# A change to a kernel

A Trainium2 kernel in raw Bass. Each change is traced through the code before it is run; then its result is given, and at the end why.

## The inputs

From the reference program:

~~~python
D_MODEL = 1024
BATCH = 1
SEQ = 256
DEPTH = 2
EPS = 1e-6
ROPE_THETA = 500000.0
Q_BLOCK = 128
D_FF = 2816
NEG_BIG = -1e30
FORCE_SCORE = 1e9
A_HEADS = 6
A_Q_RANK = 192
A_KV_RANK = 128
A_NOPE = 64
A_ROPE = 32
A_V = 64
B_HEADS = 6
B_KV_GROUPS = 2
B_HPG = B_HEADS // B_KV_GROUPS
B_DH = 64
B_ROT = B_DH // 4
CMP_LEN = 32
CMP_STRIDE = 16
SLC_LEN = 64
SLC_TOPN = 16
WINDOW = 512
C_HEADS = 4
C_DH = 32
C_ROT = C_DH // 4
MIX_WIDTH = A_HEADS * A_V + B_HEADS * B_DH + C_HEADS * 2 * C_DH
A_COLS = A_Q_RANK + A_KV_RANK + A_ROPE
B_COLS = B_HEADS * B_DH + 6 * B_KV_GROUPS * B_DH + 3 * B_HEADS
C_COLS = 3 * C_HEADS * 2 * C_DH
IN_COLS = A_COLS + B_COLS + C_COLS
DEPTH_2 = 1
D_MIX = 2 * D_MODEL
D_SSD = D_MIX // 2
D_SC = D_MIX - D_SSD
SSD_HEADDIM = 64
SSD_HEADS = D_SSD // SSD_HEADDIM
SSD_GROUPS = 4
SSD_HPG = SSD_HEADS // SSD_GROUPS
SSD_STATE = 128
SSD_CONV = 4
D_XBC = D_SSD + 2 * SSD_GROUPS * SSD_STATE
CHUNK = 128
SC_GROUPS = 16
SC_CONV = 3
N_META = 16
TOP_K = 2
def setup_inputs(seed=0):
    out = dict(first_inputs(seed))
    for name, value in second_inputs(seed + 1).items():
        if name != "x":
            out[name + "_2"] = value
    return out
def setup_inputs(seed=0):
    import zlib
    import numpy as np
    out = dict(_drawn_inputs(seed))
    spreads = {}
    factors = {'mla_q_norm': 6.252,
     'mla_kv_norm': 6.299,
     'nsa_pe_k': 5.56,
     'diff_sub_norm': 3.485,
     'ssd_conv_b_2': 2.965,
     'ssd_norm_2': 3.706,
     'sc_norm_2': 3.328,
     'norm_ffn_2': 3.145,
     'router_group_b_2': 4.363,
     'router_expert_b_2': 4.185,
     'norm_final_2': 2.833}
    for name, (base, spread) in spreads.items():
        noise = np.random.default_rng([zlib.crc32(name.encode()), seed]).standard_normal(out[name].shape)
        drawn = base * np.exp(spread * noise) if base else spread * noise
        out[name] = jnp.asarray(drawn.astype(out[name].dtype))
    for name, factor in factors.items():
        out[name] = (out[name] * factor).astype(out[name].dtype)
    return out
~~~

## The kernel

This version passes the check below. Parts that the changes do not touch are left out, as marked.

~~~python
from contextlib import ExitStack
import numpy as np
import concourse.bass as bass
from concourse import mybir
F32 = mybir.dt.float32
F32R = mybir.dt.float32r
BF16 = mybir.dt.bfloat16
I32 = mybir.dt.int32
ALU = mybir.AluOpType
ACT = mybir.ActivationFunctionType
AX = mybir.AxisListType.X
P = 128
D = 1024
KT = D // P
T = 256
META = 16
TT = T + META
FF = 2816
EPS = 1e-6
NEG = -1e30
UNIT = 2048
STEPS = FF // 256
# ... lines 23 to 49 left out
K_ID = _take(128)
# ... lines 51 to 62 left out
K_IOTA = _take(128)
K_IOTAC = _take(1)
# ... lines 65 to 98 left out
        self.sem, self.names, self.next = sem, list(names), 0
    def inc(self, name):
        assert self.names[self.next % len(self.names)] == name, (name, self.names[self.next % len(self.names)])
        self.next += 1
        return 1
    def at(self, name, round_=0):
        return round_ * len(self.names) + (self.names.index(name) + 1)
def build(nc, a, out):
    ctx = ExitStack()
    with ctx:
        def sb(name, shape, dt=F32):
            return ctx.enter_context(nc.sbuf_tensor(name, shape, dt))
        def sem(name):
            return ctx.enter_context(nc.semaphore(name))
# ... lines 113 to 119 stand in the diff
        STD = sb("STD", [P, TT])
        RSTD = sb("RSTD", [P, TT])
# ... lines 122 to 125 left out
        K = sb("K", [P, K_COLS])
        GC = sb("GC", [P, 96])
        CW = sb("CW", [P, 104])
        eps = sb("eps", [P, 1])
# ... lines 130 to 138 left out
        RSC = sb("RSC", [P, 2])
        MSS = sb("MSS", [P, 4])
        YS = sb("YS", [P, 2, 12])
# ... lines 142 to 147 left out
        psum = ctx.enter_context(nc.psum_tensor("psum", [P, 8, 512], F32))
        parts = {"one": arena, "two": arena, "moe": arena}
        def own(part, name, shape, dt=F32):
            size = 4
            for s in shape[1:]:
                size *= s
            if dt == BF16:
                size //= 2
            t = nc.alloc_sbuf_tensor_at(name, shape, dt, offset=parts[part])
            parts[part] += (size + 31) // 32 * 32
            return t
# ... lines 159 to 190 left out
        MX = own("one", "MX", [P, 4, 3])
        SUMS = own("one", "SUMS", [P, HEADS, 2])
# ... lines 193 to 236 left out
        DTX = own("two", "DTX", [P, 8, 48])
# ... lines 238 to 247 left out
        YSC = TMP[:, :, :].rearrange("p k t -> p (k t)")[:, 0:KT * T].rearrange("p (k t) -> p k t", k=KT)
        parts["moe"] = XS_AT
        RT = own("moe", "RT", [P, 2, 128])
        PX = own("moe", "PX", [P, 32])
# ... lines 252 to 261 stand in the diff
        GAINL = own("moe", "GAINL", [P, D])
        WRG = own("moe", "WRG", [P, KT, 20])
        assert parts["moe"] <= RAW_AT
        parts["moe"] = RAW_AT
        raw_x = raw + [own("moe", f"unit_raw{i}", [P, UNIT]) for i in range(3, 8)]
# ... lines 267 to 280 stand in the diff
        unit_used = sem("unit_used")
        consts_in = sem("consts_in")
# ... lines 283 to 304 left out
        SM = Marks(start_dve, ["zeros", "angles"])
        residual = sem("hybrid_residual")
# ... lines 307 to 314 stand in the diff
        query_swapped = sem("rotary_query_swapped")
        keys_copied = sem("rotary_keys_copied")
        stacks_in = [sem(f"stacks_in_{n}") for n in "kv"]
        G_BANK, U_BANK, G_BANK_1, U_BANK_1 = 4, 5, 7, 6
        def used(g, c):
            return 3 * g + (c + 4)
# ... lines 321 to 325 left out
        def split_high(act, g, c, w=UNIT):
            s = c % 3
            act.wait_ge(unit_loaded[s], 64 * g + 64 * (c // 3 + 1))
            act.wait_ge(unit_used, 3 * g + (c + 1))
            act.activation(high[s][:, 0:w], raw[s][:, 0:w], ACT.Copy).then_inc(unit_high, 1)
        def split_low(dve, g, c, w=UNIT):
            s = c % 3
            dve.wait_ge(unit_high, 3 * g + (c + 1))
            dve.tensor_tensor(low[s][:, 0:w], raw[s][:, 0:w], high[s][:, 0:w].bitcast(F32),
                              ALU.subtract).then_inc(unit_low, 1)
# ... lines 336 to 345 left out
        def late_fold(dve, i):
# ... lines 347 to 351 left out
            dve.tensor_tensor(TMP[:, 0, SEQ], TMP[:, 0, SEQ], TMP[:, 1, SEQ], ALU.add).then_inc(summed, 1)
        def late_norm_pe(pe, i):
            pe.wait_ge(consts_in, 32)
            pe.wait_ge(summed, i + 1)
            pe.matmul(psum[:, 6, SEQ], K[:, K_ONE], TMP[:, 0, SEQ], start=True, stop=True).then_inc(stat, 1)
        def late_norm_act(act, i, gain, u=U1, unit=None):
# ... lines 358 to 364 left out
            for half in range(2):
                k = slice(4 * half, 4 * half + 4)
                act.activation(TMP[:, k, SEQ], X[:, k, SEQ], ACT.Square).then_inc(squares, 1)
        def late_std_act(act, i):
            act.wait_ge(stat, i + 1)
            act.activation(STD[:, SEQ], psum[:, 6, SEQ], ACT.Sqrt, scale=1.0 / D, bias=eps[:, :]).then_inc(std, 1)
# ... lines 371 to 383 left out
        def mlp_sp(sp, l, g, c0, wg, wu, wd, small=False):
# ... lines 385 to 405 left out
        def mlp_pe(pe, f, i, g, c0, u=U1):
            def projection(bank, g_, c, first, norm=False):
# ... lines 408 to 418 left out
                mm.then_inc(unit_used, 1)
            def down(g_, c, it, first, last=False):
# ... lines 421 to 431 left out
                mm.then_inc(unit_used, 1)
# ... lines 433 to 447 left out
        def mlp_act(act, f, i, g, c0, trig=False):
            def silu_step(g_, c, it):
                act.wait_ge(gate_scaled, f * STEPS + it + 1)
                act.activation(SG[:, :, 0:T], SG[:, :, 0:T], ACT.Silu).then_inc(silu, 1)
            def high_step(it, dst=HH):
                act.wait_ge(h_ready, f * STEPS + it + 1)
                act.activation(dst[:, :, 0:T], H[:, :, 0:T], ACT.Copy).then_inc(h_high, 1)
# ... lines 455 to 478 left out
            last = STEPS - 1
# ... lines 480 to 484 left out
        def mlp_dve(dve, f, i, g, c0, vectors=False):
# ... lines 486 to 532 left out
            last = STEPS - 1
# ... lines 534 to 619 left out
        def small_loads(sp, l, group):
# ... lines 621 to 623 left out
            with nc.allow_non_contiguous_dma(reason="small vectors"):
# ... lines 625 to 644 left out
                first, last = ((0, 3), (3, 4), (4, 5), (5, len(transfers)))[group]
# ... lines 646 to 648 left out
        def mixer_sp(sp, l, g):
            rows = bass.ds(l * D, D)
            def cols(c, n):
# ... lines 652 to 990 left out
        def mixer_act(act, l, g):
            def high_of(n):
                split_high(act, g, C1 + n, UNIT if n < PROJ_UNITS else OUT_WIDTH[n - PROJ_UNITS] if n < PROJ_UNITS + OUT_UNITS else UNIT)
            def weights(h):
                act.wait_ge(DM.sem, DM.at(f"m{h}", l))
                for t, (c0, c1) in enumerate(((0, P), (P, 3 * P))):
                    ins = act.activation(PROB[:, h % 4, c0:c1], PROB[:, h % 4, c0:c1], ACT.Exp, bias=MX[:, h % 4, t:t + 1],
                                         scale=-1.0, accum_out=SUMS[:, h, t:t + 1])
# ... lines 999 to 1002 left out
            def token_values(j, mark, col):
                act.wait_ge(unit_used, used(g, C1 + j))
                for t in range(2):
                    ins = act.activation(VB[:, t, col:col + 256], psum[:, PROJ_BANK[j], t * 256:t * 256 + 256], ACT.Copy,
                                         scale=RSC[:, t:t + 1])
# ... lines 1008 to 1127 left out
        def mixer_dve(dve, l, g, i):
# ... lines 1129 to 1141 left out
            def maxima(h):
# ... lines 1143 to 1145 left out
                for t, (c0, c1, m0) in enumerate(((0, P, K_MASK.start), (P, 3 * P, K_ZERO.start))):
                    ins = dve.tensor_tensor_reduce(out=PROB[:, h % 4, c0:c1], in0=psum[:, b, c0:c1], in1=K[:, m0:K_MASK.stop],
                                                   scale=-head_of(h)[4], scalar=3e38, op0=ALU.add, op1=ALU.min,
                                                   accum_out=MX[:, h % 4, t:t + 1])
# ... lines 1150 to 1379 left out
            for j in range(4):
                if j < 3:
                    dve.wait_ge(PM.sem, PM.at(f"x{j}", l))
                else:
                    dve.wait_ge(unit_used, used(g, C3 - 1))
# ... lines 1385 to 1410 left out
        G2 = BLOCK1_UNITS // 3
        ZU, XU, SU, WU, EU = 0, 4, 12, 24, 32
        N6 = 3 * LAYERS
        W_ORDER = (4, 5, 6, 7, 0, 1, 2, 3)
# ... lines 1415 to 1421 stand in the diff
                   + ["gc0", "xs7", "tok0", "decays", "sq0", "gc1", "tok1", "lt10", "lt11", "lt12", "lt13", "sc_std0", "sq1",
                      "sch0", "gc2", "sc_std1", "ystd1", "tok2", "sq2", "sch1", "uhy1", "gc3", "lt20", "lt21", "lt22", "lt23",
                      "sc_std2", "sq3", "sc_std3", "ystd2", "sch2", "sch3", "uhy2"]
                   + ["xt0", "ss0", "ss1", "ss", "u_std", "xt1", "g_exp"])
        EM = Marks(sem("hybrid_dve"), ["m_r", "wdt_l", "rs", "u0", "u1", "rs_t", "ul0", "ul1", "rstd0"]
# ... lines 1427 to 1430 left out
                   + ["ss_sum", "group", "position", "plan", "g_sub", "comb"])
# ... lines 1432 to 1437 left out
        def banks(pair):
# ... lines 1439 to 1468 left out
        def hybrid_pe(pe):
            def z_unit(c):
# ... lines 1471 to 1473 left out
                for i in range(8):
                    n, kk = (i % 2, i // 2) if half == 0 else (i // 4, i % 4)
# ... lines 1476 to 1484 left out
                mm.then_inc(unit_used, 1)
# ... lines 1486 to 1506 left out
            def wide_unit(c, dst):
# ... lines 1508 to 1516 left out
                mm.then_inc(unit_used, 1)
# ... lines 1518 to 1668 left out
            def turned(k):
                pe.wait_ge(residual, k // 2 + 1)
                for n in range(2):
                    part, c0 = (0, k * P) if k < 4 else (1, (k - 4) * P) if k < 6 else (0, (k - 6) * P)
# ... lines 1673 to 1681 left out
                    mm.then_inc(QM.sem, QM.inc("logits"))
# ... lines 1683 to 1723 left out
        def hybrid_act(act):
# ... lines 1725 to 1759 left out
            for j in range(8):
                act.wait_ge(unit_used, used(G2, XU + j))
                for m in range(2):
                    ins = act.activation(XS[:, 2 * j + m, :], psum[:, bank_of(j) + m, 0:TT], ACT.Copy,
                                         scale=CW[:, 48 + 2 * j + m:49 + 2 * j + m])
# ... lines 1765 to 1786 left out
            def decay_exp(n, gq):
                act.wait_ge(QM.sem, QM.at(f"l{n}{gq}"))
                for r in range(4):
                    h = gq * 4 + r
                    ins = act.activation(MT[:, h, :], psum[:, L_B[n][gq], r * P:(r + 1) * P], ACT.Exp,
                                         bias=DTX[:, 3, n * 16 + h:n * 16 + h + 1])
                ins.then_inc(BM.sem, BM.inc(f"lt{n}{gq}"))
            def y_std(n):
# ... lines 1795 to 1798 left out
                for gq in range(4):
                    act.activation(XDT[:, gq * 256:gq * 256 + 256], YTOK[:, gq * 256:gq * 256 + 256], ACT.Square,
                                   accum_out=YS[:, n - 1, gq:gq + 1])
# ... lines 1802 to 1804 left out
            def y_high(n):
# ... lines 1806 to 1893 left out
        def hybrid_dve(dve):
# ... lines 1895 to 2006 left out
            for i in range(12):
# ... lines 2008 to 2036 left out
                else:
                    if i == 8:
                        scaled_tokens(2)
                    dve.wait_ge(unit_used, used(G2, c))
                    dve.tensor_tensor(YSC[:, 2 * j:2 * j + 2, :], CV[:, :, SEQ], two(psum[:, pair, :]), ALU.mult).then_inc(EM.sem, EM.inc(f"sc{j}"))
                    if i == 2:
                        dve.wait_ge(QM.sem, QM.at("s0"))
                        dve.tensor_copy(by_bank(STATE), heads(psum[:, banks(STATE_B[0]), :])).then_inc(EM.sem, EM.inc("state0"))
# ... lines 2045 to 2092 left out
            for j in range(4):
                if j < 3:
                    dve.wait_ge(QM.sem, QM.at(f"out{j}"))
                else:
                    expert_low(dve, G2, 0)
                    dve.wait_ge(unit_used, used(G2, WU + 7))
# ... lines 2099 to 2156 left out
        GROUPS, PER_GROUP = 4, 4
        PASS_UNITS = 6 * PER_GROUP
# ... lines 2159 to 2162 left out
        selected = sem("expert_selected")
        gathered = sem("expert_gathered")
        ug_high = sem("expert_ug_high")
# ... lines 2166 to 2179 stand in the diff
        hl4 = HL[:, :, :].rearrange("p m t -> p (m t)")[:, 0:DE].rearrange("p (m s) -> p m s", m=4)
        def halves(ap):
            return ap.rearrange("p (b f) -> p b f", b=2)
        def last_h(j, more):
            return (hh4, hl4) if more or j < 3 else (UH[:, 0:4, 0:P], UL[:, 0:4, 0:P])
        def unit_of(j, kind, u):
            if kind < 2:
                return (4 if j else 0) + 6 * max(j - 1, 0) + 2 * kind + u
            return (8 + 6 * j if j < 3 else 22) + u
# ... lines 2189 to 2200 left out
        def expert_high(act, q, g, e, free=None):
            act.wait_ge(raw_loaded[(e + 3) % RAWS], 48 * q + 16 * (e // RAWS + 1))
            act.wait_ge(unit_used, 3 * g + (EU + e) if free is None else free)
            act.activation(high_x[e % SPLITS][:, :], raw_x[(e + 3) % RAWS][:, :], ACT.Copy).then_inc(unit_high, 1)
        def expert_low(dve, g, e):
            dve.wait_ge(unit_high, 3 * g + (EU + e + 1))
            dve.tensor_tensor(low_x[e % SPLITS][:, :], raw_x[(e + 3) % RAWS][:, :], high_x[e % SPLITS][:, :].bitcast(F32),
                              ALU.subtract).then_inc(unit_low, 1)
# ... lines 2209 to 2219 left out
        def first_loads_sp(sp):
            sp.wait_ge(ssd_over, 1)
            sp.dma_start(GAINL[:, :], a["norm_final_2"].to_broadcast([P, D])).then_inc(gains_in, 16)
            for unit in list(expert_order())[0:5]:
                expert_load(sp, 0, *unit)
        def expert_sp(sp):
            order = list(expert_order())
            def load_some(q, group, units):
                g = G2 + q * (PASS_UNITS // 3)
                for unit in units:
                    sp.wait_ge(unit_low, 3 * g + (EU + unit_of(*unit) - RAWS + 4))
# ... lines 2231 to 2243 left out
        def router_pe(pe):
# ... lines 2245 to 2252 left out
            pe.matmul(psum[:, 2, 8:12], one_b[:, :], OH[:, 0, :], start=False, stop=False, skip_group_check=True)
            pe.matmul(psum[:, 2, 8:12], one_b[:, :], OH[:, 1, :], start=False, stop=True, skip_group_check=True)\
# ... lines 2255 to 2264 stand in the diff
        def router_act(act):
            expert_high(act, 0, G2, 0, used(G2, EU - 2))
            act.wait_ge(QM.sem, QM.at("x_t0"))
            for n in range(2):
                ins = act.activation(XTK[:, n, 0:512], psum[:, 4 + 2 * n, :], ACT.Copy)
            ins.then_inc(BM.sem, BM.inc("xt0"))
            for n in range(2):
                ins = act.activation((sg_flat, h_flat)[n], psum[:, 4 + 2 * n, :], ACT.Square, accum_out=SS[:, n, 0:1])
            ins.then_inc(BM.sem, BM.inc("ss0"))
            hh_flat, hl_flat = (t.rearrange("p m s -> p (m s)") for t in (hh4, hl4))
            act.wait_ge(QM.sem, QM.at("x_t1"))
# ... lines 2276 to 2278 left out
            act.wait_ge(QM.sem, QM.at("x_t2"))
            act.activation(hh_flat[:, 0:256], psum[:, 4, 0:256], ACT.Square, accum_out=SS[:, 0, 2:3]).then_inc(BM.sem, BM.inc("ss"))
            act.wait_ge(EM.sem, EM.at("ss_sum"))
            act.activation(RS[:, 2:4], RS[:, 0:2], ACT.Sqrt, scale=1.0 / D, bias=eps[:, :]).then_inc(BM.sem, BM.inc("u_std"))
            for n in range(2):
                act.activation(XTK[:, n, 512:768], psum[:, 5 + 2 * n, 0:256], ACT.Copy)
            act.activation(XTK[:, 0, 768:D], psum[:, 4, 0:256], ACT.Copy).then_inc(BM.sem, BM.inc("xt1"))
# ... lines 2286 to 2289 left out
            act.activation(RT[:, :, 24:32], RT[:, :, 24:32], ACT.Exp).then_inc(BM.sem, BM.inc("g_exp"))
            expert_high(act, 0, G2, 3)
            expert_high(act, 0, G2, 4)
        def router_dve(dve):
            def c(n, m=None):
                return RT[:, :, n:(n + 1 if m is None else m)]
            def wide(n):
                return c(n).to_broadcast([P, 2, 4])
            dve.wait_ge(BM.sem, BM.at("ss1"))
            dve.tensor_tensor(RS[:, 0:2], SS[:, :, 0], SS[:, :, 1], ALU.add)
            dve.wait_ge(QM.sem, QM.at("x_t2"))
# ... lines 2301 to 2306 left out
            dve.tensor_tensor(RS[:, 0:2], RS[:, 0:2], SS[:, :, 2], ALU.add).then_inc(EM.sem, EM.inc("ss_sum"))
            dve.wait_ge(BM.sem, BM.at("u_std"))
            dve.wait_ge(QM.sem, QM.at("logits"))
# ... lines 2310 to 2321 left out
            dve.tensor_tensor(OH[:, :, :], c(28, 32), wide(22), ALU.is_equal).then_inc(EM.sem, EM.inc("group"))
# ... lines 2323 to 2330 left out
            dve.wait_ge(QM.sem, QM.at("counts"))
# ... lines 2332 to 2339 left out
            dve.tensor_tensor(POS0[:, :], RT[:, :, 101], RT[:, :, 104], ALU.add).then_inc(EM.sem, EM.inc("position"))
# ... lines 2341 to 2360 left out
            dve.tensor_tensor(c(28, 32), c(56, 60), wide(60), ALU.subtract).then_inc(EM.sem, EM.inc("g_sub"))
# ... lines 2362 to 2382 left out
            dve.drain()
            dve.tensor_tensor(c(118), c(116), c(117), ALU.mult)
# ... lines 2385 to 2404 stand in the diff
                    for n in range(2):
                        mm = pe.matmul(psum[:, GATHER_B[half], kk * P:kk * P + P], XTK[:, n, k * P:k * P + P], SEL[:, n, :],
                                       start=(kk == 0 and n == 0), stop=(n == 1), skip_group_check=True)
# ... lines 2408 to 2451 stand in the diff
                        pe.wait_ge(ug_low, 2 * q + (u + 1))
                    pe.wait_ge(unit_low, 3 * g + (EU + e + 4))
                    for kk in range(4):
                        k = 4 * u + kk
                        w = slice(kk * 512, kk * 512 + 512)
                        pe.matmul(psum[:, bank, :], UH[:, k, 0:P], high_x[s][:, w], start=(k == 0), stop=False)
                        pe.matmul(psum[:, bank, :], UL[:, k, 0:P], high_x[s][:, w], start=False, stop=False)
                        mm = pe.matmul(psum[:, bank, :], UH[:, k, 0:P], low_x[s][:, w], start=False, stop=(k == KT - 1))
                    mm.then_inc(unit_used, 1)
# ... lines 2461 to 2465 left out
            def down(g, j, q, more):
                pe.wait_ge(h_low, (4 * q + (EB + j)) + 1)
                hh, hl = last_h(j, more)
                for u in range(2):
# ... lines 2470 to 2473 left out
                    pe.wait_ge(unit_low, 3 * g + (EU + e + 4))
                    for half in range(2):
                        dst = psum[:, Y_B + half, :]
                        for kk in range(2):
                            m = 2 * u + kk
                            first, final = j == 0 and m == 0, j == 3 and m == 3
                            w = slice(kk * D + half * 512, kk * D + half * 512 + 512)
                            pe.matmul(dst, hh[:, m, :], high_x[s][:, w], start=first, stop=False, skip_group_check=True)
                            pe.matmul(dst, hl[:, m, :], high_x[s][:, w], start=False, stop=False, skip_group_check=True)
                            mm = pe.matmul(dst, hh[:, m, :], low_x[s][:, w], start=False, stop=final, skip_group_check=True)
# ... lines 2484 to 2513 stand in the diff
                act.activation(last_h(j, more)[0], psum[:, T_B, :].rearrange("p (m s) -> p m s", m=4), ACT.Copy).then_inc(h_high, 1)
            def silu_step(j, q, g):
                if j:
# ... lines 2517 to 2527 stand in the diff
                    for d in range(1 if j == 1 else 0, 4):
# ... lines 2529 to 2547 stand in the diff
            one_pass(0, True, first=True)
            with act.Fori(1, last) as q:
# ... lines 2550 to 2560 stand in the diff
                hh, hl = last_h(j, more)
                dve.tensor_tensor(hl, psum[:, T_B, :].rearrange("p (m s) -> p m s", m=4), hh.bitcast(F32), ALU.subtract)\
                   .then_inc(h_low, 1)
# ... lines 2564 to 2581 stand in the diff
                        expert_low(dve, g, base)
                        expert_low(dve, g, base + 1)
                        product(g, j - 1, q)
# ... lines 2585 to 2613 stand in the diff
            one_pass(0, True, first=True)
# ... lines 2615 to 2635 stand in the diff
        PI_2 = float(np.float32(round((TWO_PI - PI_1) * 2 ** 20) / 2 ** 20))
# ... lines 2637 to 2641 left out
        def start_sp(sp):
            sp.dma_start(K[:, K_INV], a["constants"][:, K_INV]).then_inc(angles_in, 16)
            sp.dma_start(POS_I[:, :], a["positions"].to_broadcast([P, T])).then_inc(angles_in, 16)
            sp.dma_start(K[:, K_ID], a["constants"][:, K_ID]).then_inc(identity_in, 16)
# ... lines 2646 to 2657 left out
        def start_pe_program(pe):
            pe.nop().then_inc(unit_used, 3)
# ... lines 2660 to 2671 left out
        def start_act_program(act):
# ... lines 2673 to 2683 left out
            for j in range(2):
                act.activation(X[:, 2 * j:2 * j + 2, SEQ], two(psum[:, 1 + j, :]), ACT.Copy).then_inc(x_ready, 1)
            split_high(act, 0, 0)
            for part in (slice(K_ID.stop, K_INV.start), slice(K_INV.stop, K_COLS)):
                act.dma_start(K[:, part], a["constants"][:, part]).then_inc(consts_in, 16)
            act.wait_ge(start_pe, 3)
            act.activation(GC[:, 0:88], psum[:, 0, 0:88], ACT.Copy)
            act.activation(CW[:, :], psum[:, 0, P:P + 104], ACT.Copy).then_inc(start_act, 1)
# ... lines 2692 to 2733 left out
        def _(sp):
# ... lines 2735 to 2739 left out
                mlp_sp(sp, l, g, C3, a["ffn2_wg"], a["ffn2_wu"], a["ffn2_wd"])
# ... lines 2741 to 2752 stand in the diff
            for l in range(LAYERS):
# ... lines 2754 to 2802 left out
        def _(pool):
            pool.wait_ge(consts_in, 32)
# ... lines 2805 to 2810 stand in the diff
TILED = ("ffn1_norm", "mix_norm", "ffn2_norm", "norm_mix_2", "norm_ffn_2", "ssd_norm_2",
# ... lines 2812 to 2847 left out
~~~

## The check

Each version is built for the chip and then run in the instruction-level simulator with its race detector on. The run must end, and the outputs must be finite and agree with the reference within bounds. A version can fail by a data race, a semaphore race, a deadlock, NaN or inf, wrong values, a read of memory that it has not written, or a refusal by the build. The simulator fills memory that was never written with NaN and refuses most reads of bytes that still belong to an earlier tile.

## Change 1, to the kernel above

~~~diff
--- before.py
+++ after.py
@@ -113,7 +113,9 @@
         raw = [sb(f"unit_raw{i}", [P, UNIT]) for i in range(3)]
         high = [sb(f"unit_high{i}", [P, UNIT], F32R) for i in range(3)]
         low = [sb(f"unit_low{i}", [P, UNIT], F32R) for i in range(3)]
+        X_AT = nc.sbuf_base if not callable(nc.sbuf_base) else nc.sbuf_base()
         X = sb("X", [P, KT, TT])
+        TMP_AT = nc.sbuf_base if not callable(nc.sbuf_base) else nc.sbuf_base()
         TMP = sb("TMP", [P, KT, TT])
         UH = sb("UH", [P, KT, TT], F32R)
         UL = sb("UL", [P, KT, TT], F32R)
@@ -252,10 +254,13 @@
         PLAN = own("moe", "PLAN", [P, 4], I32)
         POS0 = own("moe", "POS0", [P, 2])
         POSQ = own("moe", "POSQ", [P, 2])
-        POSB = own("moe", "POSB", [P, T])
         SEL = own("moe", "SEL", [P, 2, P])
-        SELT = own("moe", "SELT", [P, T], F32R)
-        WSLOT = own("moe", "WSLOT", [P, 4])
+        ONE_HOT = own("moe", "ONE_HOT", [P, 2, P], F32R)
+        WSLOT = own("moe", "WSLOT", [P, 6])
+        ROWS = own("moe", "ROWS", [P, 2], I32)
+        SSQ = own("moe", "SSQ", [P, 2])
+        YBIAS = own("moe", "YBIAS", [P, 1])
+        YSTD = own("moe", "YSTD", [P, 2])
         OH = own("moe", "OH", [P, 2, 4], BF16)
         SS = own("moe", "SS", [P, 2, 3])
         RS = own("moe", "RS", [P, 4])
@@ -267,14 +272,15 @@
         assert parts["moe"] <= parts["two"]
         parts["moe"] = arena
         XTK = own("moe", "XTK", [P, 2, D])
-        YTH = own("moe", "YTH", [P, D], F32R)
-        YTL = own("moe", "YTL", [P, D], F32R)
+        XSLOT = own("moe", "XSLOT", [P, D])
+        USLOT = own("moe", "USLOT", [P, D])
         assert parts["moe"] <= YH_AT
         parts["moe"] = YH_AT
         high_x = high + [own("moe", "unit_high3", [P, UNIT], F32R)]
         low_x = low + [own("moe", "unit_low3", [P, UNIT], F32R)]
         assert parts["moe"] <= XS_AT
-        OTOK = TMP[:, :, :].rearrange("p k t -> p (k t)")[:, 0:2 * D].rearrange("p (t d) -> p t d", t=2)
+        XTH = nc.alloc_sbuf_tensor_at("XTH", [P, 2, D], F32R, offset=X_AT)
+        XTL = nc.alloc_sbuf_tensor_at("XTL", [P, 2, D], F32R, offset=TMP_AT)
         unit_loaded = [sem(f"unit_loaded{i}") for i in range(3)]
         unit_high = sem("unit_high_ready")
         unit_low = sem("unit_low_ready")
@@ -307,8 +313,6 @@
         ssd_over = sem("hybrid_scan_over")
         gains_in = sem("gain_rows_in")
         raw_loaded = [sem(f"expert_raw_loaded{i}") for i in range(8)]
-        out_ready = sem("out_ready")
-        out_done = sem("out_done")
         mixer_free = sem("mixer_free")
         swapped = [sem(f"rotary_swapped{n}") for n in range(5)]
         key_swapped = sem("rotary_key_swapped")
@@ -1415,7 +1419,7 @@
         QM = Marks(sem("hybrid_pe"), ["stat", "sum0", "meta_t", "rs_t", "dt_t", "dt", "tok0", "cum", "s0", "tok1", "l10", "l11", "l12",
                                       "sc_stat0", "l13", "y1", "s1", "sc_stat1", "tok2", "f1", "l20", "l21", "l22", "l23", "sc_stat2",
                                       "y2", "sc_stat3", "f2", "out0", "out1", "out2",
-                                      "x_t0", "x_t1", "x_t2", "logits", "counts", "position_b"])
+                                      "x_t0", "x_t1", "x_t2", "logits", "counts"])
         BM = Marks(sem("hybrid_act"), ["m_std", "wdt_h", "std", "m_n", "uh0", "uh1", "z0", "std0", "xg", "z1"]
                    + [x for j in range(8) for x in [f"x{j}"] + (["dtt"] if j == 0 else [f"xs{j - 1}"])
                       + (["dt_exp", "a_exp"] if j == 4 else [])]
@@ -2166,14 +2170,27 @@
         ug_low = sem("expert_ug_low")
         w_gathered = sem("expert_w_gathered")
         y_half = sem("expert_y_half_done")
-        y_high = sem("expert_y_high")
-        y_low = sem("expert_y_low")
-        scattered = sem("expert_scattered")
-        added = sem("expert_added")
-        final_sq = sem("final_squares")
+        one_hot = sem("expert_one_hot")
+        x_high = sem("expert_tokens_high")
+        x_low = sem("expert_tokens_low")
+        tok_gathered = sem("expert_rows_gathered")
+        slot_info = sem("expert_slot_info")
+        u_slot = sem("expert_rows_scaled")
+        slot_copied = sem("expert_rows_copied")
+        y_added = sem("expert_rows_added")
+        row_sq = sem("expert_row_squares")
+        row_bias = sem("expert_row_bias")
+        row_std = sem("expert_row_std")
+        rows_ready = sem("expert_rows_ready")
+        index_ready = sem("expert_row_index")
+        extra_ready = sem("expert_extra_index")
+        last_index = sem("expert_last_index")
+        last_rows = sem("expert_last_rows")
+        rows_out = sem("expert_rows_out")
         G_B, U_B, Y_B, T_B, W_B = 0, 1, 2, 4, 7
         GATHER_B = (5, 6)
-        SCATTER_B = (2, 5)
+        TURN_B = (7, 1)
+        NOBODY = 4096
         h_flat = H[:, :, :].rearrange("p m t -> p (m t)")[:, 0:DE]
         sg_flat = SG[:, :, :].rearrange("p m t -> p (m t)")[:, 0:DE]
         hh4 = HH[:, :, :].rearrange("p m t -> p (m t)")[:, 0:DE].rearrange("p (m s) -> p m s", m=4)
@@ -2255,10 +2272,6 @@
               .then_inc(QM.sem, QM.inc("counts"))
             unread_products(5)
             pe.wait_ge(EM.sem, EM.at("position"))
-            for n in range(2):
-                mm = pe.matmul(psum[:, 3, n * P:n * P + P], POS0[:, n:n + 1].to_broadcast([P, P]), K[:, K_ID],
-                               start=(n == 0), stop=True, skip_group_check=True)
-            mm.then_inc(QM.sem, QM.inc("position_b"))
             pe.wait_ge(BM.sem, BM.at("xt1"))
             gather_pe(pe, 0)
             unread_products(5)
@@ -2385,20 +2398,27 @@
             dve.drain()
             dve.reciprocal(c(118), c(118))
             dve.drain()
-            dve.tensor_tensor(RT[:, :, 119], RT[:, :, 118], RS[:, 2:4], ALU.mult)
-            dve.drain()
-            dve.tensor_tensor(c(92, 96), c(112, 116), wide(119), ALU.mult).then_inc(EM.sem, EM.inc("comb"))
-            dve.wait_ge(QM.sem, QM.at("position_b"))
-            dve.tensor_copy(POSB[:, :], psum[:, 3, 0:T])
+            dve.tensor_copy(RT[:, :, 120], RS[:, 0:2])
+            for n in range(2):
+                dve.tensor_scalar(RT[:, n, 121:122], K[:, K_IOTAC], float(n * P - NOBODY), None, ALU.add)
+            dve.tensor_tensor(c(122, 126), c(112, 116), wide(118), ALU.mult).then_inc(EM.sem, EM.inc("comb"))
+            one_hot_of(dve, POS0)
         def select(dve):
             dve.drain()
             for n in range(2):
                 ins = dve.tensor_scalar(SEL[:, n, :], K[:, K_IOTA], POSQ[:, n:n + 1], RS[:, n:n + 1], ALU.is_equal, ALU.mult)
             ins.then_inc(selected, 1)
-            dve.drain()
+        def one_hot_of(dve, positions):
+            for n in range(2):
+                ins = dve.tensor_scalar(ONE_HOT[:, n, :], K[:, K_IOTA], positions[:, n:n + 1], None, ALU.is_equal)
+            ins.then_inc(one_hot, 1)
+        def next_one_hot(dve, q):
+            dve.wait_ge(tok_gathered, 2 * q + 2)
             dve.tensor_scalar(POSQ[:, :], POSQ[:, :], float(P), None, ALU.subtract)
+            dve.drain()
+            one_hot_of(dve, POSQ)
         def gather_pe(pe, q):
-            pe.wait_ge(selected, q + 1)
+            pe.wait_ge(selected, 1)
             for half in range(2):
                 for kk in range(4):
                     k = 4 * half + kk
@@ -2408,44 +2428,56 @@
                 mm.then_inc(gathered, 1)
         def ffn_gain(k):
             return GC[:, 64 + k:65 + k]
-        def evacuate_act(act, q):
+        def evacuate_act(act, q, banks=(5, 6)):
             for half in range(2):
                 act.wait_ge(gathered, 2 * q + (half + 1))
                 for kk in range(4):
                     k = 4 * half + kk
-                    ins = act.activation(UH[:, k, 0:P], psum[:, GATHER_B[half], kk * P:kk * P + P], ACT.Copy, scale=ffn_gain(k))
+                    ins = act.activation(UH[:, k, 0:P], psum[:, banks[half], kk * P:kk * P + P], ACT.Copy, scale=ffn_gain(k))
                 ins.then_inc(ug_high, 1)
-        def evacuate_dve(dve, q):
+        def evacuate_dve(dve, q, banks=(5, 6)):
             for half in range(2):
                 dve.wait_ge(ug_high, 2 * q + (half + 1))
                 for kk in range(4):
                     k = 4 * half + kk
-                    ins = dve.scalar_tensor_tensor(out=UL[:, k, 0:P], in0=psum[:, GATHER_B[half], kk * P:kk * P + P], scalar=ffn_gain(k),
+                    ins = dve.scalar_tensor_tensor(out=UL[:, k, 0:P], in0=psum[:, banks[half], kk * P:kk * P + P], scalar=ffn_gain(k),
                                                    in1=UH[:, k, 0:P].bitcast(F32), op0=ALU.mult, op1=ALU.subtract)
                 ins.then_inc(ug_low, 1)
-        def scatter_pe(pe, q):
+        def rows_pe(pe, q, first=False):
+            pe.wait_ge(one_hot, q + 1)
+            if first:
+                pe.wait_ge(x_low, 2)
+            else:
+                pe.wait_ge(slot_copied, q)
             for half in range(2):
-                pe.wait_ge(y_low, 2 * q + (half - 1))
                 for n in range(2):
-                    for part, y in enumerate((YTH, YTL)):
-                        mm = pe.matmul(psum[:, SCATTER_B[n] + half, :], SELT[:, n * P:n * P + P], y[:, half * 512:half * 512 + 512],
-                                       start=(part == 0), stop=(part == 1), skip_group_check=True)
-                    mm.then_inc(scattered, 1)
-        def add_dve(dve, q, n):
-            dve.wait_ge(scattered, 4 * q + (n - 1))
-            return dve.tensor_tensor(halves(XTK[:, n, :]), psum[:, SCATTER_B[n]:SCATTER_B[n] + 2, :], halves(XTK[:, n, :]), ALU.add)
+                    for part, x in enumerate((XTH, XTL)):
+                        mm = pe.matmul(psum[:, GATHER_B[half], :], ONE_HOT[:, n, :], x[:, n, half * 512:half * 512 + 512],
+                                       start=(n == 0 and part == 0), stop=(n == 1 and part == 1), skip_group_check=True)
+                mm.then_inc(tok_gathered, 1)
+        def turn_pe(pe, q):
+            for half in range(2):
+                pe.wait_ge(u_slot, 2 * q + (half - 1))
+                for kk in range(4):
+                    k = 4 * half + kk
+                    mm = pe.transpose(psum[:, TURN_B[half], kk * P:kk * P + P], USLOT[:, k * P:k * P + P], K[:, K_ID])
+                mm.then_inc(gathered, 1)
         def expert_pe(pe):
             pe.wait_ge(EM.sem, EM.at("plan"))
             last = (GROUPS - 1) + pe.value_load(PLAN[0:1, 0:1], min_val=0, max_val=1)
-            def slot_weights():
-                pe.wait_ge(EM.sem, EM.at("comb"))
+            def slot_weights(q):
+                if q is None:
+                    pe.wait_ge(EM.sem, EM.at("comb"))
+                    pe.wait_ge(one_hot, 1)
+                else:
+                    pe.wait_ge(one_hot, q + 1)
                 for n in range(2):
-                    mm = pe.matmul(psum[:, W_B, 0:4], SEL[:, n, :], RT[:, n, 92:96], start=(n == 0), stop=(n == 1))
+                    mm = pe.matmul(psum[:, W_B, 0:6], ONE_HOT[:, n, :].bitcast(F32), RT[:, n, 120:126], start=(n == 0), stop=(n == 1))
                 mm.then_inc(w_gathered, 1)
             def projection(bank, g, j, kind, q, first=False):
                 for u in range(2):
                     if first and j == 1 and kind == 0 and u == 1:
-                        slot_weights()
+                        slot_weights(None)
                     e = unit_of(j, kind, u)
                     s = e % SPLITS
                     if e < 2:
@@ -2484,30 +2516,31 @@
                         if j == 3 and u == 1 and half == 0:
                             mm.then_inc(y_half, 1)
                     mm.then_inc(unit_used, 1)
+                    if j == 3 and u == 0 and more:
+                        turn_pe(pe, q + 1)
             def one_pass(q, more, first=False):
                 g = G2 + 8 * q
                 projection(G_B, g, 0, 0, q)
                 projection(U_B, g, 0, 1, q)
-                if not first:
-                    slot_weights()
-                    scatter_pe(pe, q)
                 for j in range(1, PER_GROUP):
                     pe.wait_ge(silu, 4 * q + (EB + j))
                     projection(G_B, g, j, 0, q, first)
                     transposes(j - 1, q)
                     projection(U_B, g, j, 1, q)
                     if j == 1 and not first:
-                        pe.wait_ge(added, 2 * q)
+                        pe.wait_ge(y_added, 2 * q)
+                    if j == 2 and first:
+                        rows_pe(pe, 0, True)
                     down(g, j - 1, q, more)
                 if more:
                     transposes(3, q)
-                    gather_pe(pe, q + 1)
+                    slot_weights(q + 1)
+                    rows_pe(pe, q + 1)
                 down(g, 3, q, more)
             one_pass(0, True, first=True)
             with pe.Fori(1, last) as q:
                 one_pass(q, True)
             one_pass(last, False)
-            scatter_pe(pe, last + 1)
         def expert_act(act):
             def high_step(j, q, more):
                 act.wait_ge(h_trans, 4 * q + (j + 1))
@@ -2517,11 +2550,24 @@
                     act.wait_ge(h_ready, 4 * q + (EB + j))
                 act.wait_ge(unit_used, used(g, EU + unit_of(j, 0, 1)))
                 act.activation(sg_flat, psum[:, G_B, :], ACT.Silu).then_inc(silu, 1)
+            def row_std_of(q):
+                for half in range(2):
+                    cols = slice(half * 512, half * 512 + 512)
+                    act.wait_ge(y_added, 2 * q + (half + 1))
+                    ins = act.activation(USLOT[:, cols], XSLOT[:, cols], ACT.Square, accum_out=SSQ[:, half:half + 1])
+                    if half == 0:
+                        ins.then_inc(row_sq, 1)
+                act.drain()
+                act.wait_ge(row_bias, q + 1)
+                act.activation(YSTD[:, 0:1], SSQ[:, 1:2], ACT.Sqrt, scale=1.0 / D, bias=YBIAS[:, :]).then_inc(row_std, 1)
             act.wait_ge(EM.sem, EM.at("plan"))
             last = (GROUPS - 1) + act.value_load(PLAN[0:1, 0:1], min_val=0, max_val=1)
             def one_pass(q, more, first=False):
                 g = G2 + 8 * q
                 act.activation(STD[:, 0:1], eps[:, :], ACT.Silu)
+                if first:
+                    for n in range(2):
+                        act.activation(XTH[:, n, :], XTK[:, n, :], ACT.Copy).then_inc(x_high, 1)
                 silu_step(0, q, g)
                 for j in range(1, PER_GROUP):
                     base = unit_of(j, 0, 0)
@@ -2529,19 +2575,28 @@
                         expert_high(act, q, g, base + d)
                     high_step(j - 1, q, more)
                     silu_step(j, q, g)
+                    if j == 1 and not first:
+                        row_std_of(q - 1)
+                        act.activation(STD[:, 0:1], eps[:, :], ACT.Silu)
+                    if j == 3:
+                        if not first:
+                            act.wait_ge(rows_out, 16 * q if more else 64)
+                        act.wait_ge(tok_gathered, 2 * q + 2)
+                        act.activation(halves(XSLOT[:, :]), psum[:, GATHER_B[0]:GATHER_B[1] + 1, :], ACT.Copy).then_inc(slot_copied, 1)
                     for d in range(4, 6):
                         expert_high(act, q, g, base + d)
                 for d in range(2):
                     expert_high(act, q, g, unit_of(3, 2, d))
                 high_step(3, q, more)
                 if more:
-                    evacuate_act(act, q + 1)
+                    act.wait_ge(slot_info, q + 2)
+                    for half in range(2):
+                        cols = slice(half * 512, half * 512 + 512)
+                        act.wait_ge(tok_gathered, 2 * q + (half + 3))
+                        act.activation(USLOT[:, cols], psum[:, GATHER_B[half], :], ACT.Copy, scale=WSLOT[:, 0:1]).then_inc(u_slot, 1)
+                    evacuate_act(act, q + 1, TURN_B)
                     for d in range(3):
                         expert_high(act, q, g, PASS_UNITS + d)
-                act.wait_ge(y_half, q + 1)
-                act.activation(YTH[:, 0:512], psum[:, Y_B, :], ACT.Copy).then_inc(y_high, 1)
-                act.wait_ge(unit_used, used(g, EU + unit_of(3, 2, 1)))
-                act.activation(YTH[:, 512:D], psum[:, Y_B + 1, :], ACT.Copy).then_inc(y_high, 1)
                 if more:
                     for d in range(3, AHEAD):
                         expert_high(act, q, g, PASS_UNITS + d)
@@ -2550,11 +2605,7 @@
                 one_pass(q, True)
             one_pass(last, False)
             act.activation(STD[:, 0:1], eps[:, :], ACT.Sqrt, bias=eps[:, :])
-            for n in range(2):
-                act.wait_ge(added, 2 * last + (n + 1))
-                act.activation(psum[:, 0:2, :], halves(XTK[:, n, :]), ACT.Square, accum_out=SS[:, n, 0:1])
-                act.drain()
-                act.activation(RS[:, 2 + n:3 + n], SS[:, n, 0:1], ACT.Sqrt, scale=1.0 / D, bias=eps[:, :]).then_inc(final_sq, 1)
+            row_std_of(last)
         def expert_dve(dve):
             def low_step(j, q, more):
                 dve.wait_ge(h_high, (4 * q + (EB + j)) + 1)
@@ -2564,18 +2615,37 @@
             def product(g, j, q):
                 dve.wait_ge(silu, (4 * q + (EB + j)) + 1)
                 dve.wait_ge(unit_used, used(g, EU + unit_of(j, 1, 1)))
-                dve.scalar_tensor_tensor(out=h_flat, in0=sg_flat, scalar=WSLOT[:, j:j + 1], in1=psum[:, U_B, :],
+                dve.scalar_tensor_tensor(out=h_flat, in0=sg_flat, scalar=WSLOT[:, 2 + j:3 + j], in1=psum[:, U_B, :],
                                          op0=ALU.mult, op1=ALU.mult).then_inc(h_ready, 1)
+            def row_add(half):
+                cols = slice(half * 512, half * 512 + 512)
+                dve.tensor_tensor(XSLOT[:, cols], psum[:, Y_B + half, :], XSLOT[:, cols], ALU.add).then_inc(y_added, 1)
+            def row_bias_of(q):
+                dve.wait_ge(row_sq, q + 1)
+                dve.tensor_scalar(YBIAS[:, :], SSQ[:, 0:1], 1.0 / D, EPS, ALU.mult, ALU.add).then_inc(row_bias, 1)
+            def rows_of(q, signal):
+                dve.wait_ge(row_std, q + 1)
+                dve.reciprocal(YSTD[:, 1:2], YSTD[:, 0:1])
+                dve.drain()
+                for half in range(2):
+                    cols = slice(half * 512, half * 512 + 512)
+                    dve.scalar_tensor_tensor(out=XSLOT[:, cols], in0=XSLOT[:, cols], scalar=YSTD[:, 1:2], in1=GAINL[:, cols],
+                                             op0=ALU.mult, op1=ALU.mult).then_inc(signal, 1)
+            dve.wait_ge(gains_in, 16)
             last = (GROUPS - 1) + dve.value_load(PLAN[0:1, 0:1], min_val=0, max_val=1)
             def one_pass(q, more, first=False):
                 g = G2 + 8 * q
                 expert_low(dve, g, 5)
-                dve.wait_ge(w_gathered, q + 1)
-                dve.tensor_copy(WSLOT[:, :], psum[:, W_B, 0:4])
-                dve.drain()
+                if first:
+                    dve.wait_ge(w_gathered, 1)
+                    dve.tensor_copy(WSLOT[:, :], psum[:, W_B, 0:6]).then_inc(slot_info, 1)
+                    dve.drain()
                 product(g, 0, q)
-                for n in range(0 if first else 2):
-                    add_dve(dve, q, n).then_inc(added, 1)
+                if not first:
+                    dve.wait_ge(unit_used, 3 * g + EU)
+                    dve.wait_ge(slot_copied, q)
+                    for half in range(2):
+                        row_add(half)
                 for j in range(1, PER_GROUP):
                     base = unit_of(j, 0, 0)
                     if j > 1:
@@ -2585,29 +2655,38 @@
                     expert_low(dve, g, base + 2)
                     expert_low(dve, g, base + 3)
                     low_step(j - 1, q, more)
+                    if j == 1 and not first:
+                        row_bias_of(q - 1)
                     expert_low(dve, g, base + 4)
                     expert_low(dve, g, base + 5)
-                    if j == 1 and more:
-                        select(dve)
-                    if j == 2:
-                        dve.tensor_scalar(SELT[:, :], POSB[:, :], K[:, K_IOTAC], None, ALU.is_equal)
-                        dve.drain()
-                        dve.tensor_scalar(POSB[:, :], POSB[:, :], float(P), None, ALU.subtract)
+                    if j == 2 and not first:
+                        rows_of(q - 1, rows_ready)
+                        if not more:
+                            dve.tensor_scalar(ROWS[:, 1:2], PX[:, 8:9], -float(NOBODY), float(NOBODY), ALU.mult, ALU.add)
+                            dve.drain()
+                            dve.tensor_tensor(ROWS[:, 1:2], ROWS[:, 1:2], ROWS[:, 0:1], ALU.add).then_inc(extra_ready, 1)
+                    if j == 3:
+                        if not first:
+                            dve.wait_ge(rows_out, 16 * q if more else 64)
+                        ins = dve.tensor_scalar(ROWS[:, 0:1], WSLOT[:, 1:2], float(NOBODY), None, ALU.add)
+                        if more:
+                            ins.then_inc(index_ready, 1)
+                            next_one_hot(dve, q)
+                        else:
+                            ins.then_inc(last_index, 1)
                 product(g, 3, q)
                 expert_low(dve, g, unit_of(3, 2, 0))
                 if more:
                     expert_low(dve, g, unit_of(3, 2, 1))
                 low_step(3, q, more)
                 if more:
-                    evacuate_dve(dve, q + 1)
+                    dve.wait_ge(w_gathered, q + 2)
+                    dve.tensor_copy(WSLOT[:, :], psum[:, W_B, 0:6]).then_inc(slot_info, 1)
+                    evacuate_dve(dve, q + 1, TURN_B)
                     for d in range(3):
                         expert_low(dve, g, PASS_UNITS + d)
                 else:
                     expert_low(dve, g, unit_of(3, 2, 1))
-                for half in range(2):
-                    cols = slice(half * 512, half * 512 + 512)
-                    dve.wait_ge(y_high, 2 * q + (half + 1))
-                    dve.tensor_tensor(YTL[:, cols], psum[:, Y_B + half, :], YTH[:, cols].bitcast(F32), ALU.subtract).then_inc(y_low, 1)
                 if more:
                     for d in range(3, AHEAD):
                         expert_low(dve, g, PASS_UNITS + d)
@@ -2615,21 +2694,30 @@
             with dve.Fori(1, last) as q:
                 one_pass(q, True)
             one_pass(last, False)
+            dve.wait_ge(slot_copied, last + 1)
+            dve.wait_ge(y_half, last + 1)
+            row_add(0)
+            dve.wait_ge(unit_used, 3 * (G2 + 8 * last) + (EU + PASS_UNITS))
+            row_add(1)
+            row_bias_of(last)
+            rows_of(last, last_rows)
+        def expert_pool(pool):
             for n in range(2):
-                for half in range(2):
-                    cols = slice(half * 512, half * 512 + 512)
-                    dve.wait_ge(scattered, 4 * last + (2 * half + n + 1))
-                    ins = dve.tensor_tensor(XTK[:, n, cols], psum[:, SCATTER_B[n] + half, :], XTK[:, n, cols], ALU.add)
-                ins.then_inc(added, 1)
-            dve.wait_ge(gains_in, 16)
-            for n in range(2):
-                dve.wait_ge(final_sq, n + 1)
-                dve.reciprocal(RS[:, n:n + 1], RS[:, 2 + n:3 + n])
-                dve.drain()
-                for half in range(2):
-                    cols = slice(half * 512, half * 512 + 512)
-                    dve.scalar_tensor_tensor(out=OTOK[:, n, cols], in0=XTK[:, n, cols], scalar=RS[:, n:n + 1], in1=GAINL[:, cols],
-                                             op0=ALU.mult, op1=ALU.mult).then_inc(out_ready, 1)
+                pool.wait_ge(x_high, n + 1)
+                pool.tensor_tensor(XTL[:, n, :], XTK[:, n, :], XTH[:, n, :].bitcast(F32), ALU.subtract).then_inc(x_low, 1)
+            def rows_store(column):
+                pool.indirect_dma_start(out[:, :], bass.IndirectOffsetOnAxis(ap=ROWS[:, column:column + 1], axis=0), XSLOT[:, :], None,
+                                        bounds_check=T - 1, oob_is_err=False).then_inc(rows_out, 16)
+            for q in range(GROUPS - 1):
+                pool.wait_ge(index_ready, q + 1)
+                pool.wait_ge(rows_ready, 2 * q + 2)
+                rows_store(0)
+            pool.wait_ge(extra_ready, 1)
+            rows_store(1)
+            pool.wait_ge(last_index, 1)
+            pool.wait_ge(last_rows, 2)
+            rows_store(0)
+            pool.wait_ge(rows_out, 16 * (GROUPS + 1))
         POS_I = nc.alloc_sbuf_tensor_at("POS_I", [P, T], I32, offset=parts["one"])
         TWO_PI = 6.283185307179586
         PI_1 = 6.28125
@@ -2741,12 +2829,6 @@
             start_small_sp(sp)
             hybrid_sp(sp)
             expert_sp(sp)
-            for n in range(2):
-                for half in range(2):
-                    cols = slice(half * 512, half * 512 + 512)
-                    sp.wait_ge(out_ready, 2 * n + half + 1)
-                    sp.dma_start(out[n * P:n * P + P, cols], OTOK[:, n, cols]).then_inc(out_done, 16)
-            sp.wait_ge(out_done, 64)
         @block.tensor
         def _(pe):
             start_pe_program(pe)
@@ -2805,6 +2887,7 @@
             for l in range(LAYERS):
                 mixer_pool(pool, l)
             hybrid_pool(pool)
+            expert_pool(pool)
 STACKED = {"ffn1_wg": 0, "ffn1_wu": 0, "ffn1_wd": 0, "ffn2_wg": 0, "ffn2_wu": 0, "ffn2_wd": 0, "w_in": 0, "w_out": 0,
            "mla_w_uq": 0, "mla_w_ukv": 0, "nsa_phi_k1": 0, "nsa_phi_v1": 0, "nsa_phi_k2": 0, "nsa_phi_v2": 0,
            "w_in_2": 0, "w_out_2": 0, "router_group_w_2": 0, "router_expert_w_2": 0, "x": 0}
~~~

### Trace

1. Hunks in diff order.
- X_AT and TMP_AT record the SBUF base before X and TMP.
- The moe part loses POSB and SELT. It gains ONE_HOT, ROWS, SSQ, YBIAS and YSTD, and WSLOT grows to 6 columns.
- XSLOT and USLOT replace YTH and YTL. XTH and XTL lie over X and TMP. OTOK goes.
- out_ready, out_done and mark "position_b" go, with their incs and waits.
- New semaphores run from one_hot to rows_out. TURN_B=(7,1), NOBODY=4096.
- router_pe loses the bank 3 broadcast. router_dve fills RT 120:126 and calls one_hot_of.
- select no longer subtracts P; next_one_hot does.
- The evacuations take a banks argument. rows_pe writes banks 5 and 6, turn_pe writes 7 and 1. scatter_pe and add_dve go.
- PE, ACT and DVE passes are rewired: XSLOT gets the rows, Y is added, normalised, and stored by Pool.
- DVE gets a new tail, expert_pool is new, and the sp output DMAs go.

2. Aliases. X is 8·272·4 = 8704 B and XTH is 2·1024·4 = 8192 B, so it fits; TMP and XTL are the same. YTH/YTL and XSLOT/USLOT are equal in size. The small buffers: the removed ones are 1024+1024+16 (rounded 32) B; ONE_HOT is 1024 B, and the rest are 32 B each. The part shrinks.

3. Are XTH and XTL written before use? ACT writes XTH from XTK in pass 0 (`x_high`), Pool waits `x_high, n+1` and writes XTL (`x_low`), PE waits `x_low, 2` before rows_pe. ACT's own XTK reads come after its waits for "x_t2", "ss_sum" and "plan". Pool operands are all in SBUF, so legal. The last readers of X and TMP are partly in left-out lines; what is printed shows ACT past x_t2. No failure shown.

4. Slot data. RT 120 is RS[:,0:2], 121 is n·128+p−4096, 122:126 are the combine weights without RS[:,2:4], which fits an unscaled ONE_HOT. `psum[:, W_B, 0:6]` gives WSLOT; product uses column 2+j, up to 5. An empty slot gives index 0+4096, beyond bounds_check T−1 with oob_is_err=False, so it is skipped. Correct.

5. Bank 7 holds slot weights and then the transposes. Can turn_pe overwrite unread weights? turn_pe waits u_slot; ACT issues that after `slot_info, q+2`, which DVE increments on its copy of bank 7. For q=0: turn_pe(1) half 0 waits u_slot 2·1−1=1, half 1 waits 2; ACT gives 2 per pass. Bank 1 was last read by product(3), before h_low, which down(3) awaits. The next projection waits `ug_low, 2*q+(u+1)`, after the evacuation. Closed.

6. ONE_HOT. Pass 0: slot_weights(None) and rows_pe(0) read it; next_one_hot waits tok_gathered 2, then rewrites it and gives one_hot 2. slot_weights(1) waits one_hot 2, rows_pe(1) also slot_copied 1, given by ACT at j=3. Middle pass q=2: next_one_hot waits 6, the three gathers of passes 0 to 2. Both counts match. POSQ is reduced by P once per pass; a drain separates the subtraction from its reader.

7. Stores. last is 3 or 4. Pool stores 0, 1, 2 on index_ready 1..3 and rows_ready 2, 4, 6. In pass q, j=3, ACT and DVE wait rows_out 16q, so store q−1 has landed. In the last pass they wait 64: three stores plus the extra one. The final store follows last_index and last_rows, and Pool waits 80. With last=4 the extra index equals ROWS[:,0], so pass 3's rows go out; with last=3 the index is at least 4096 and nothing is written. With last=3 store 2 and the extra one may be in flight together, but the waiter asks for the full 64, and their destinations do not meet. No cycle: rows_of at j=2 needs row_std, given by ACT at j=1 after y_added and row_bias, both given by DVE earlier.

8. Unit counts. `used(g, c)` is 3g+c+4; the start nop adds 3, so the count after unit c is 3g+c+1+3. expert_high confirms it: the slot of unit e is free when unit e−4 is used, and it waits 3g+EU+e. unit_of gives j=3 down units 22 and 23, j=2 down units 20 and 21. The finish of unit 23 is therefore 3g+EU+27. The removed ACT line agrees: `act.wait_ge(unit_used, used(g, EU + unit_of(3, 2, 1)))` guarded the read of Y_B+1 with that value.

9. Middle-pass row_add. `dve.wait_ge(unit_used, 3 * g + EU)` at pass q is 3g'+EU+24 for the previous pass g', i.e. only unit 20 done. Is Y_B then still being written? Immediately before, product(g,0,q) waits `used(g, EU + unit_of(j, 1, 1))` = 3g+EU+7, unit 3 of this pass, which PE issues after the previous down(3). MATMULs complete in order, so banks 2 and 3 are finished. The weak wait is harmless there. PE's next write into these banks waits `y_added, 2*q`. Closed.

10. The tail of expert_dve:
 `dve.wait_ge(y_half, last + 1)` then row_add(0);
 `dve.wait_ge(unit_used, 3 * (G2 + 8 * last) + (EU + PASS_UNITS))` then row_add(1).
With g = G2+8·last the second value is 3g+EU+24, the count after unit 20, a down unit of j=2. Unit 23 gives 3g+EU+27, three more. No next-pass product stands in front here.

11. Does y_half cover half 1? It is incremented on the matmul with j=3, u=1, half=0. After it PE issues, for half=1, 2 kk × 3 = 6 matmuls into `psum[:, Y_B + 1, :]`, bank 3. The increment says nothing of them. The unit_used wait has long been met when y_half arrives.

12. Does another DVE wait cover it? Before the tail come `expert_low(dve, g, unit_of(3,2,1))`, which waits unit_high, and `slot_copied, last+1`, from ACT's j=3. Both precede down(3). row_add(0) reads bank 2 and gives time but no order. So row_add(1) reads bank 3 while six matmuls still write it: an unordered PE write and VectorE read of one bank × quadrants. The Trainium skill's PSUM page describes this as a collision between engines, which the hardware does not arbitrate. The partial sum would also miss terms of m=2 and 3.

13. Remaining: row_std_of(last) waits y_added 2·last+2, available. `act.drain()` precedes the Sqrt. USLOT as scratch for Square follows y_added of the new pass, after turn_pe. No further failure is seen.

14. Ranking: the tail read of Y_B+1 has no ordering on any schedule, since its threshold is three units early and y_half marks only half 0. Everything earlier closes. The forecast is a race on PSUM bank 3 between the last half-1 matmuls and row_add(1); wrong values would be only its consequence.

Verdict before the run: it fails with a data race (chance of passing: 6 in 100).

### Result

The version failed with a data race.

~~~text
PsumBankConflict: PSUM bank conflict (core 0): DVE READ(psum) and the earlier PE WRITE(psum) both use PSUM bank 3, partitions 0-31, and nothing orders them: the earlier instruction is PE instruction #11203 and engine DVE is only synchronized with PE instructions through #11197.
Prior Instruction I-8404 :  PE Matmult out=[dt.float32@psum_set+1536:[[4096, 128], [1, 512]]] in=[dt.float32r@unit_low3_133_set+1536:[[2048, 128], [1, 512]], dt.float32r@UH_set+816:[[2176, 128], [1, 128]]] start_tensor_calc=False stop_tensor_calc=True tile_size=(128, 128) tile_position=(0, 0)  update:S[unit_used]++1
Current Instruction I-12395 : DVE TensorTensor wait:S[unit_used]>=R[DVE_tmp_12385] out=[dt.float32@XSLOT_130_set+512:[[1024, 128], [1, 512]]] in=[dt.float32@psum_set+1536:[[4096, 128], [1, 512]], dt.float32@XSLOT_130_set+512:[[1024, 128], [1, 512]]] op=AluOpType.add  update:S[expert_rows_added]++1
~~~

## Trying a fix

Steps 10 to 12 found this. PE #11203 closes the six bank 3 matmuls that follow #11197, whose `y_half` DVE awaited. Unit 23 needs `used`'s 3g+EU+27, not EU+24. `row_add` in later passes has the same three-unit shortfall, masked by `product`; both waits are mended.

~~~diff
--- before.py
+++ after.py
@@ -2643,5 +2643,5 @@
                 product(g, 0, q)
                 if not first:
-                    dve.wait_ge(unit_used, 3 * g + EU)
+                    dve.wait_ge(unit_used, 3 * g + (EU + 3))
                     dve.wait_ge(slot_copied, q)
                     for half in range(2):
@@ -2698,5 +2698,5 @@
             dve.wait_ge(y_half, last + 1)
             row_add(0)
-            dve.wait_ge(unit_used, 3 * (G2 + 8 * last) + (EU + PASS_UNITS))
+            dve.wait_ge(unit_used, 3 * (G2 + 8 * last) + (EU + PASS_UNITS + 3))
             row_add(1)
             row_bias_of(last)
~~~

The tail now waits for the increment on the last matmul of unit 23, the message's #11203, so bank 3 is complete before it is read. PE reaches that count without needing anything from the DVE tail, so no deadlock follows. The middle wait asks 3g+EU+3, below the 3g+EU+7 that `product` has already met. What remains is the last normalisation and store, and the comparison of values, which the race hid; both close on reading. Chance of passing: 85 in 100.

The patched version passed the check.

The run confirms that the tail wait at `EU + PASS_UNITS + 3` orders `row_add(1)` after unit 23, and that no later fault fails the check; the patched version was not run on a chip. The patch cures the race and gives up only the unsafe overlap with half 1's matmuls. The middle edit adds no order, since `product` already waits for more, and no run tested it alone.

## Why change 1 failed

The deciding rule is from the Trainium skill's PSUM page: two engines must not be on one bank and quadrant at the same time. The hardware does not arbitrate, so a chip could collide or add an unfinished sum (not run).

Before the change, ACT waited for the last down unit before it copied the second half of Y, and DVE read that bank only after `y_high`. The change removed both.

The trace in hindsight. The forecast was right. Steps 10 and 11 decided it, and both hold: the threshold was three units low, and `y_half` spoke for half 0 alone.

Step 9's claim that the weak middle wait is harmless also holds: the wait in `product` asks for four more than the 3g+EU+3 that is needed.

Step 3 rested partly on left-out lines for the last readers of X and TMP. Step 7's index values rested on `PX[:, 8:9]`, whose writer is not printed. The patched version leaves both unchanged, so its pass shows no failure from either on the checked inputs, in the simulator only.

To carry over. When another engine reads a PSUM bank that PE writes, as after a split of the evacuation into halves, check that the reading engine has waited, there or earlier, directly or through a signal that another engine gives after such a wait, for at least the count that the last matmul into that bank, or a later matmul or drain of PE, carries. Do this separately for the tail, where no next-pass wait stands in front to hide a count that is too low.
